# A change to a kernel

A Trainium2 kernel in Tile for eight cores. Each change is traced through the code before it is run; then its result is given, and at the end why.

## The reference

~~~python
import math
import jax, jax.numpy as jnp
from jax import lax
import numpy as np
D_MODEL = 1024
BATCH = 1
SEQ = 2048
DEPTH = 1
CHUNK = 64
Q_BLOCK = 128
EPS = 1e-6
FOX_HEADS = 8
FOX_HD = 64
FOX_W = FOX_HEADS * FOX_HD
MLA_HEADS = 8
MLA_NOPE = 64
MLA_ROPE = 32
MLA_V = 64
Q_LORA = 256
KV_LORA = 128
ROPE_THETA = 10000.0
MLA_W = MLA_HEADS * MLA_V
MIX_W = FOX_W + MLA_W
IN_SIZES = (FOX_W, FOX_W, FOX_W, FOX_HEADS, Q_LORA, KV_LORA, MLA_ROPE)
IN_COLS = int(sum(IN_SIZES))
IN_SPLITS = [int(s) for s in np.cumsum(IN_SIZES)[:-1]]
D_FF = 4 * D_MODEL
kernel_name = "hymba_fox_mla_sqrelu_block"
def _rmsnorm(x, g):
    xf = x.astype(jnp.float32)
    y = xf * lax.rsqrt(jnp.mean(xf * xf, axis=-1, keepdims=True) + EPS)
    return (y * g.astype(jnp.float32)).astype(x.dtype)
def _rope(x, pos):
    half = x.shape[-1] // 2
    inv = ROPE_THETA ** (-jnp.arange(half, dtype=jnp.float32) / half)
    ang = pos.astype(jnp.float32)[:, None] * inv[None, :]
    cos = jnp.cos(ang).astype(x.dtype)
    sin = jnp.sin(ang).astype(x.dtype)
    x1, x2 = x[..., :half], x[..., half:]
    return jnp.concatenate([x1 * cos - x2 * sin, x2 * cos + x1 * sin], axis=-1)
def _block_sweep(q, k, v, block_bias, scale):
    b, h, s, dk = q.shape
    nb = s // Q_BLOCK
    qb = q.reshape(b, h, nb, Q_BLOCK, dk).transpose(2, 0, 1, 3, 4)
    def one(args):
        i, qi = args
        logits = jnp.einsum('bhqd,bhkd->bhqk', qi, k).astype(jnp.float32) * scale
        probs = jax.nn.softmax(logits + block_bias(i), axis=-1)
        return jnp.einsum('bhqk,bhkd->bhqd', probs.astype(v.dtype), v)
    out = lax.map(one, (jnp.arange(nb), qb))
    return out.transpose(1, 2, 0, 3, 4).reshape(b, h, s, v.shape[-1])
def _hybrid_mixer(h, pos, w_in, b_f, g_q, w_q_up, g_kv, w_kv_up, w_o):
    b, s, _ = h.shape
    p = jnp.einsum('bsd,dc->bsc', h, w_in)
    fq, fk, fv, f_logit, q_lat, kv_lat, k_rope_raw = jnp.split(p, IN_SPLITS, axis=-1)
    kpos = jnp.arange(s)
    def heads(t, nh):
        return t.reshape(b, s, nh, -1).transpose(0, 2, 1, 3)
    fq, fk, fv = heads(fq, FOX_HEADS), heads(fk, FOX_HEADS), heads(fv, FOX_HEADS)
    log_f = jax.nn.log_sigmoid((f_logit + b_f).astype(jnp.float32))
    logcum = jnp.cumsum(log_f, axis=1).transpose(0, 2, 1)
    def fox_bias(i):
        start = i * Q_BLOCK
        cq = lax.dynamic_slice_in_dim(logcum, start, Q_BLOCK, axis=2)
        qpos = start + jnp.arange(Q_BLOCK)
        mask = kpos[None, :] <= qpos[:, None]
        return jnp.where(mask, cq[..., None] - logcum[:, :, None, :], -jnp.inf)
    o_fox = _block_sweep(fq, fk, fv, fox_bias, 1.0 / math.sqrt(FOX_HD))
    cq = jnp.einsum('bsr,rc->bsc', _rmsnorm(q_lat, g_q), w_q_up)
    cq = heads(cq, MLA_HEADS)
    q_mla = jnp.concatenate([cq[..., :MLA_NOPE], _rope(cq[..., MLA_NOPE:], pos)], axis=-1)
    ckv = jnp.einsum('bsr,rc->bsc', _rmsnorm(kv_lat, g_kv), w_kv_up)
    ckv = heads(ckv, MLA_HEADS)
    k_nope, v_mla = ckv[..., :MLA_NOPE], ckv[..., MLA_NOPE:]
    k_rope = _rope(k_rope_raw, pos)[:, None]
    k_mla = jnp.concatenate(
        [k_nope, jnp.broadcast_to(k_rope, (b, MLA_HEADS, s, MLA_ROPE))], axis=-1)
    def chunk_bias(i):
        qpos = i * Q_BLOCK + jnp.arange(Q_BLOCK)
        mask = (kpos // CHUNK)[None, :] <= (qpos // CHUNK)[:, None]
        return jnp.where(mask, jnp.float32(0.0), jnp.float32(-jnp.inf))[None, None]
    o_mla = _block_sweep(q_mla, k_mla, v_mla, chunk_bias,
                         1.0 / math.sqrt(MLA_NOPE + MLA_ROPE))
    o = jnp.concatenate([o_fox, o_mla], axis=1)
    o = o.transpose(0, 2, 1, 3).reshape(b, s, MIX_W)
    return jnp.einsum('bsc,cd->bsd', o, w_o)
def setup_float32(seed: int = 0) -> dict:
    key = jax.random.key(0)
    ks = jax.random.split(key, 16)
    L = DEPTH
    def w(k, shape, fan_in):
        return jax.random.normal(k, shape, jnp.float32) * fan_in ** -0.5
    def gain(k, shape):
        return 1.0 + 0.05 * jax.random.normal(k, shape, jnp.float32)
    return {
        "x": jax.random.normal(ks[0], (BATCH, SEQ, D_MODEL), jnp.float32),
        "g_mix": gain(ks[1], (L, D_MODEL)),
        "w_in": w(ks[2], (L, D_MODEL, IN_COLS), D_MODEL),
        "b_f": 3.0 + 0.5 * jax.random.normal(ks[3], (L, FOX_HEADS), jnp.float32),
        "g_q": gain(ks[4], (L, Q_LORA)),
        "w_q_up": w(ks[5], (L, Q_LORA, MLA_HEADS * (MLA_NOPE + MLA_ROPE)), Q_LORA),
        "g_kv": gain(ks[6], (L, KV_LORA)),
        "w_kv_up": w(ks[7], (L, KV_LORA, MLA_HEADS * (MLA_NOPE + MLA_V)), KV_LORA),
        "w_o": w(ks[8], (L, MIX_W, D_MODEL), MIX_W),
        "g_mlp": gain(ks[9], (L, D_MODEL)),
        "w_ff1": w(ks[10], (L, D_MODEL, D_FF), D_MODEL),
        "w_ff2": w(ks[11], (L, D_FF, D_MODEL), D_FF),
        "g_final": gain(ks[12], (D_MODEL,)),
    }
def reference_float32(x, g_mix, w_in, b_f, g_q, w_q_up, g_kv, w_kv_up, w_o,
              g_mlp, w_ff1, w_ff2, g_final):
    pos = jnp.arange(x.shape[1])
    for l in range(DEPTH):
        h = _rmsnorm(x, g_mix[l])
        x = x + _hybrid_mixer(h, pos, w_in[l], b_f[l], g_q[l], w_q_up[l],
                              g_kv[l], w_kv_up[l], w_o[l])
        h2 = _rmsnorm(x, g_mlp[l])
        u = jnp.einsum('bsd,df->bsf', h2, w_ff1[l])
        x = x + jnp.einsum('bsf,fd->bsd', jnp.square(jax.nn.relu(u)), w_ff2[l])
    return _rmsnorm(x, g_final)
_drawn_inputs = setup_float32
def setup_float32(seed=0):
    import zlib
    import numpy as np
    out = dict(_drawn_inputs(seed))
    spreads = {}
    factors = {'g_mix': 2.825, 'g_q': 8.0, 'g_kv': 8.0, 'g_mlp': 4.827}
    for name, (base, spread) in spreads.items():
        noise = np.random.default_rng([zlib.crc32(name.encode()), seed]).standard_normal(out[name].shape)
        drawn = base * np.exp(spread * noise) if base else spread * noise
        out[name] = __import__('jax').numpy.asarray(drawn.astype(out[name].dtype))
    for name, factor in factors.items():
        out[name] = (out[name] * factor).astype(out[name].dtype)
    return out
def setup_inputs():
    return {k: jnp.asarray(v).astype(jnp.bfloat16) for k, v in setup_float32(0).items()}
def reference(**inputs):
    out = reference_float32(**{k: v.astype(jnp.float32) for k, v in inputs.items()})
    return jax.tree.map(lambda v: v.astype(jnp.bfloat16), out)
~~~

## The kernel

This version passes the check below.

~~~python
from contextlib import ExitStack
import numpy as np
import concourse.bass as bass
from concourse import mybir
from concourse.replica_groups import get_cc_xor_peer_info
F32 = mybir.dt.float32
F16 = mybir.dt.float16
BF = mybir.dt.bfloat16
ALU = mybir.AluOpType
ACT = mybir.ActivationFunctionType
AX = mybir.AxisListType
GROUPS = [list(range(8))]
def input_shard_spec():
    return {}
def _consts():
    pos = np.arange(2048, dtype=np.float32)
    inv = (np.float32(10000.0) ** (-np.arange(16, dtype=np.float32) / np.float32(16))).astype(np.float32)
    ang = (pos[:, None] * inv[None, :]).astype(np.float32)
    cos, sin = np.cos(ang).astype(np.float32), np.sin(ang).astype(np.float32)
    c32 = np.concatenate([cos, cos], axis=1).T
    s32 = np.concatenate([sin, sin], axis=1).T
    csT = np.stack([np.tile(c32, (4, 1)), np.tile(s32, (4, 1))], axis=1).reshape(128, 4096)
    csR = np.concatenate([cos, cos, -sin, sin], axis=1).copy()
    ident = np.eye(128, dtype=np.float32)
    q = np.arange(128)[:, None]
    k = np.arange(128)[None, :]
    mf = np.where(k > q, -1e30, 0.0).astype(np.float32)
    mm = np.where((k // 64) > (q // 64), -1e30, 0.0).astype(np.float32)
    big = np.concatenate([ident, mf, mm], axis=1)
    a = np.arange(16) % 2 * 8 + np.arange(16) // 2
    U = (a[:, None] < a[None, :]).astype(np.float32)
    augf = np.zeros((33, 8, 2, 2, 128), np.float32)
    augf[0, :, 0], augf[1, :, 0] = -64.0, -1.0
    augf[2, :, 1], augf[3, :, 1] = 64.0, 1.0
    augf[32, :, 1] = -1.0
    augm = np.zeros((2, 8, 2, 2, 128), np.float32)
    augm[0, :, 1] = -1.0
    augm[1, :, 0, :, 0:64] = 1.0
    augm[1, :, 1, :, 64:128] = -60000.0
    augf, augm = (a.transpose(0, 2, 1, 3, 4) for a in (augf, augm))
    return csT, csR, big, U, augf.reshape(33, 4096), augm.reshape(2, 4096)
def kernel(tc, ins, outs):
    nc = tc.nc
    out = outs[0]
    csT, csR, big_np, U_np, augf_np, augm_np = _consts()
    with ExitStack() as es:
        def sb(name, bufs=1, **kw):
            return es.enter_context(tc.sbuf_pool(name=name, bufs=bufs, **kw))
        main = sb("main")
        qkp = tc.sbuf_pool(name="qk", bufs=1, side="right")
        qk = qkp.__enter__()
        ps = {
            n: es.enter_context(tc.psum_pool(name=f"ps_{n}", bufs=k)) for n, k in (("s", 2), ("g", 2), ("a", 2), ("m", 1), ("t", 1))
        }
        PE, POOL, DVE, ACTE = (getattr(mybir.EngineType, n) for n in ("PE", "Pool", "DVE", "Activation"))
        def pt(n, shape=(128, 512), dt=F32):
            return ps[n].tile(list(shape), dt, name=n)
        turn = [0]
        def pany():
            turn[0] += 1
            return pt("sga"[turn[0] % 3])
        qkf = qk.tile([128, 2, 8, 2, 128], F16, name="QKF")
        qkm = qk.tile([128, 2, 8, 2, 128], F16, name="QKM")
        QKF, QKM = (a[:].rearrange("p w r t i -> p r w t i") for a in (qkf, qkm))
        VALL = qk.tile([128, 8, 2, 2, 65], F16, name="VALL")
        FALL = main.tile([16, 128], F32, name="FALL")
        OTA = main.tile([128, 8, 128], F16, name="OTA")
        OTB = main.tile([128, 8, 128], F16, name="OTB")
        OT = [OTA, OTB]
        YA = nc.dram_tensor("ya", [8, 128, 1024], BF)
        ccs = ExitStack()
        cc = ccs.enter_context(
            tc.collective(
                replica_groups=GROUPS,
                sems=9,
                shared_outs=[qkf[0:64], qkm[0:96], VALL[:], FALL[:], OTA[:], OTB[:], YA[:, :, :]],
            )
        )
        def after(ins, dep):
            if dep is not None:
                tc.add_manual_dep(
                    ins.ins, dep.ins.name,
                    mybir.DependencyInfo(mybir.DependencyClass.Sync, mybir.DependencyReason.DATA), reason="paced load",
                )
        d_big = nc.inline_tensor(big_np.astype(mybir.dt.np(BF)), name="cbig")
        d_U = nc.inline_tensor(U_np, name="cU")
        d_csT = nc.inline_tensor(csT, name="ccsT")
        d_csR = nc.inline_tensor(csR, name="ccsR")
        d_augf = nc.inline_tensor(augf_np.astype(np.float16), name="caugf")
        d_augm = nc.inline_tensor(augm_np.astype(np.float16), name="caugm")
        p1 = tc.sbuf_pool(name="p1", bufs=1, side="right")
        p1c = p1.__enter__()
        bigc = main.tile([128, 384], BF, name="bigc")
        win = p1c.tile([128, 8, 1960], BF, name="win")
        win_d = ins["w_in"][0].rearrange("(k p) c -> p k c", p=128)
        xs = [main.tile([128, 1024], BF, name=f"x{t}") for t in range(2)]
        gall = p1c.tile([19, 128], BF, name="gall")
        nc.vector.memset(qkf[96:128], 0.0)
        nc.vector.memset(qkm[96:128], 0.0)
        pid = nc.scalar.partition_id()
        for t in range(2):
            nc.scalar.dma_start(out=xs[t][:], in_=ins["x"][0, bass.ds(pid * 128 + t * 1024, 128), :])
        nc.sync.dma_start(out=bigc[:], in_=d_big[:, :])
        nc.sync.dma_start(out=gall[0:8], in_=ins["g_mix"][0].rearrange("(k p) -> k p", p=128))
        nc.sync.dma_start(out=gall[8:10], in_=ins["g_q"][0].rearrange("(k p) -> k p", p=128))
        nc.sync.dma_start(out=gall[10:11], in_=ins["g_kv"][0].rearrange("(k p) -> k p", p=128))
        nc.sync.dma_start(out=gall[11:19], in_=ins["g_mlp"][0].rearrange("(k p) -> k p", p=128))
        nc.sync.dma_start(out=win[:, :, 1536:1960], in_=win_d[:, :, 1536:1960])
        csr = main.tile([128, 2, 64], F32, name="csr")
        cst = p1c.tile([128, 2, 2, 128], F32, name="cst")
        bf_ = main.tile([8, 1], F32, name="bf")
        bfh = main.tile([8, 1], BF, name="bfh")
        U = main.tile([16, 16], F32, name="U")
        gfin = main.tile([128, 1024], BF, name="gfin")
        pid_g = nc.gpsimd.partition_id()
        nc.gpsimd.dma_start(out=csr[:], in_=d_csR[:, :].rearrange("(t r) c -> r t c", t=2)[bass.ds(pid_g * 128, 128), :, :])
        nc.sync.dma_start(out=bfh[:], in_=ins["b_f"][0].rearrange("(k p) -> k p", p=1))
        for lo in (0, 256, 512, 768):
            nc.sync.dma_start(out=win[:, :, lo:lo + 256], in_=win_d[:, :, lo:lo + 256])
        nc.gpsimd.dma_start(
            out=cst[:].rearrange("p w t i -> p (w t) i"),
            in_=d_csT[:, :].rearrange("c (w r) -> c w r", w=4)[:, :, bass.ds(pid_g * 128, 128)],
        )
        wqr = p1c.tile([128, 2, 8, 96], BF, name="wqr")
        wkr = p1c.tile([128, 8, 2, 64], BF, name="wkr")
        wqn = p1c.tile([128, 2, 512], BF, name="wqn")
        wqp = p1c.tile([128, 2, 2, 256], BF, name="wqp")
        wkv = p1c.tile([128, 2, 8, 64], BF, name="wkv")
        nc.sync.dma_start(
            out=wqr[:].rearrange("p k h c -> p k (h c)"), in_=ins["w_q_up"][0].rearrange("(k p) c -> p k c", p=128)
        )
        nc.sync.dma_start(out=wkr[:].rearrange("p h w d -> p (h w d)"), in_=ins["w_kv_up"][0])
        nc.sync.dma_start(out=U[:], in_=d_U[:, :])
        nc.sync.dma_start(out=qkf[64:97].rearrange("p w r t i -> p (w r t i)"), in_=d_augf[:, :])
        for n, row in enumerate((96, 127)):
            nc.sync.dma_start(out=qkm[row:row + 1].rearrange("p w r t i -> p (w r t i)"), in_=d_augm[n:n + 1, :])
        nc.sync.dma_start(out=win[:, :, 1024:1536], in_=win_d[:, :, 1024:1536])
        idb = bigc[:, 0:128]
        maskf = bigc[:, 128:256]
        maskm = bigc[:, 256:384]
        id16 = main.tile([128, 128], F16, name="id16")
        gT = main.tile([128, 19], F32, name="gT")
        gm, glat, gml = gT[:, 0:8], gT[:, 8:11], gT[:, 11:19]
        mhalf = main.tile([128, 2], F32, name="mhalf")
        ones16 = main.tile([16, 128], F32, name="ones16")
        sV = p1c.tile([128, 8, 2, 2, 65], F16, name="sV")
        warm = p1c.tile([128, 512], BF, name="warm")
        wA = sb("wA")
        wo = wA.tile([128, 8, 1024], BF, name="wo")
        W1 = [wA.tile([128, 8, 1024], BF, name=f"W1_{c}") for c in range(3)]
        junk = p1c.tile([128, 1024], BF, name="junk")
        def rms(ss, n):
            r = main.tile([128, n], F32, name="rstd", bufs=4)
            nc.gpsimd.tensor_scalar(out=r[:], in0=ss[:], scalar1=1e-6, scalar2=None, op0=ALU.add)
            nc.gpsimd.tensor_tensor(out=r[:], in0=r[:], in1=mhalf[:, 0:n], op=ALU.pow)
            return r
        front = ExitStack()
        front.enter_context(tc.manual_schedule(engines={PE, POOL, DVE, ACTE}))
        nc.vector.memset(warm[:], 0.0)
        wp = pt("a")
        for i in range(10):
            nc.tensor.matmul(wp[:], warm[:, 0:128], warm[:], start=True, stop=True)
        nc.gpsimd.memset(mhalf[:], -0.5)
        nc.gpsimd.memset(ones16[:], 1.0)
        nc.gpsimd.memset(sV[:, :, :, :, 64:65], 1.0)
        nc.vector.tensor_copy(id16[:], idb)
        nc.scalar.preload_act_table_set("natural_log_exp_and_others")
        hT = p1c.tile([128, 8, 2, 128], F16, name="hT")
        gp = pt("m", (128, 19), BF)
        nc.tensor.transpose(gp[:], gall[:], bigc[0:19, 0:19])
        for i in range(4):
            nc.tensor.matmul(wp[:], warm[:, 0:128], warm[:], start=True, stop=True)
        for t in range(2):
            ss = main.tile([128, 1], F32, name="ss", bufs=4)
            nc.scalar.activation(junk[:], xs[t][:], ACT.Square, scale=1.0 / 32, accum_out=ss[:])
            r = rms(ss, 1)
            dr = p1c.tile([128, 128], F16, name="dr", bufs=2)
            nc.vector.tensor_scalar(out=dr[:], in0=idb, scalar1=r[:, 0:1], scalar2=None, op0=ALU.mult)
            if t == 0:
                nc.vector.tensor_copy(gT[:], gp[:])
            for e in range(2):
                tp = pt("sg"[e], (128, 4, 128))
                for k in range(4):
                    nc.tensor.matmul(
                        tp[:, k, :], xs[t][:, (e * 4 + k) * 128:(e * 4 + k + 1) * 128], dr[:], start=True, stop=True
                    )
                nc.vector.tensor_tensor(
                    out=hT[:, e * 4:e * 4 + 4, t, :], in0=tp[:],
                    in1=gm[:, e * 4:e * 4 + 4].unsqueeze(2).to_broadcast([128, 4, 128]), op=ALU.mult,
                )
        def hTk(k):
            return hT[:, k].rearrange("p t i -> p (t i)")
        latT = p1c.tile([128, 3, 2, 128], F16, name="latT")
        krT = p1c.tile([128, 2, 128], F16, name="krT")
        z = p1c.tile([8, 256], F32, name="z")
        lns = []
        def latents(t):
            pl = pt("a")
            for k in range(8):
                nc.tensor.matmul(pl[:, 0:424], hT[:, k, t, :], win[:, k, 1536:1960], start=(k == 0), stop=(k == 7))
            ss = main.tile([128, 2], F32, name="ss2", bufs=2)
            nc.scalar.activation(junk[:, 0:256], pl[:, 8:264], ACT.Square, scale=1.0 / 16, accum_out=ss[:, 0:1])
            nc.scalar.activation(
                junk[:, 256:384], pl[:, 264:392], ACT.Square, scale=float(128 ** -0.5), accum_out=ss[:, 1:2]
            )
            r = rms(ss, 2)
            ln = p1c.tile([128, 424], F16, name="ln", bufs=2)
            t1 = p1c.tile([128, 32], F32, name="t1", bufs=2)
            t2 = p1c.tile([128, 32], F32, name="t2", bufs=2)
            nc.vector.tensor_copy(ln[:, 416:424], pl[:, 0:8])
            nc.vector.tensor_tensor(out=t1[:], in0=pl[:, 392:424], in1=csr[:, t, 0:32], op=ALU.mult)
            nc.vector.tensor_tensor(out=t2[:, 0:16], in0=pl[:, 408:424], in1=csr[:, t, 32:48], op=ALU.mult)
            nc.vector.tensor_tensor(out=t2[:, 16:32], in0=pl[:, 392:408], in1=csr[:, t, 48:64], op=ALU.mult)
            nc.vector.tensor_tensor(out=ln[:, 384:416], in0=t1[:], in1=t2[:], op=ALU.add)
            nc.vector.tensor_scalar(out=ln[:, 0:256], in0=pl[:, 8:264], scalar1=r[:, 0:1], scalar2=None, op0=ALU.mult)
            nc.vector.tensor_scalar(out=ln[:, 256:384], in0=pl[:, 264:392], scalar1=r[:, 1:2], scalar2=None, op0=ALU.mult)
            lns.append(ln)
        def latents_T(t):
            ln = lns[t]
            tp = pt("t", (128, 4, 128), F16)
            nc.tensor.transpose(tp[0:40, 3, :], ln[:, 384:424], id16[:])
            for k in range(3):
                nc.tensor.transpose(tp[:, k, :], ln[:, k * 128:(k + 1) * 128], id16[:])
            nc.vector.tensor_scalar(
                out=z[:, t * 128:(t + 1) * 128], in0=tp[32:40, 3, :], scalar1=bf_[:, 0:1], scalar2=None, op0=ALU.add
            )
            nc.vector.tensor_copy(krT[64:96, t, :], tp[0:32, 3, :])
            nc.vector.tensor_tensor(
                out=latT[:, :, t, :], in0=tp[:, 0:3, :], in1=glat.unsqueeze(2).to_broadcast([128, 3, 128]), op=ALU.mult
            )
        def latk(k):
            return latT[:, k].rearrange("p t i -> p (t i)")
        sF = p1c.tile([64, 8, 512], F16, name="sF")
        def foxqk(w, cp):
            pq = pany()
            for j in range(2):
                lo = w * 512 + (cp * 2 + j) * 128
                for k in range(8):
                    nc.tensor.matmul(
                        pq[:, j * 256:(j + 1) * 256], win[:, k, lo:lo + 128], hTk(k), start=(k == 0), stop=(k == 7)
                    )
            pv = pq[:].rearrange("p (j f) -> p j f", j=2)
            dst = sF[:, cp * 4:cp * 4 + 4, w * 256:(w + 1) * 256].rearrange("p (j e) f -> p j e f", e=2)
            nc.scalar.copy(dst[:, :, 0, :], pv[0:64])
            nc.vector.tensor_copy(dst[:, :, 1, :], pv[64:128])
        def send_qk(dst, rows, src, w, sem):
            inc = cc.remote_dma_broadcast_einops(
                dst[0:rows, w].rearrange("p r t i -> p r (t i)"), src[0:rows, :, w * 256:(w + 1) * 256],
                remote_sem=cc.sems[sem], rearrange="R p S f -> S p R f",
            )
            cc.wait_inc(cc.sems[sem], inc, acquire=[dst[0:rows, w]])
        latents(0)
        latents(1)
        nc.vector.tensor_copy(bf_[:], bfh[:])
        foxqk(0, 0)
        latents_T(0)
        for k in range(2):
            pr = wqp[:, k].rearrange("p w (h c) -> p w h c", c=32)
            nc.vector.tensor_copy(pr[:, 0], wqr[:, k, :, 64:96])
            nc.vector.tensor_scalar(
                out=pr[:, 1, :, 0:16], in0=wqr[:, k, :, 80:96], scalar1=-1.0, scalar2=None, op0=ALU.mult
            )
            nc.vector.tensor_copy(pr[:, 1, :, 16:32], wqr[:, k, :, 64:80])
        foxqk(0, 1)
        latents_T(1)
        az = p1c.tile([8, 256], F32, name="az")
        lf = p1c.tile([8, 256], F32, name="lf")
        nc.vector.scalar_tensor_tensor(out=az[:], in0=z[:], scalar=-1.0, in1=z[:], op0=ALU.mult, op1=ALU.max)
        nc.scalar.activation(az[:], az[:], ACT.Exp, scale=-1.0)
        nc.scalar.activation(az[:], az[:], ACT.Ln, bias=1.0)
        nc.vector.scalar_tensor_tensor(out=lf[:], in0=z[:], scalar=0.0, in1=az[:], op0=ALU.min, op1=ALU.subtract)
        inc = cc.remote_dma_broadcast_einops(
            FALL[:], lf[:], remote_sem=cc.sems[0], rearrange="R S (t i) -> S (R t) i", sizes={"t": 2}
        )
        cc.wait_inc(cc.sems[0], inc, acquire=[FALL[:]])
        sM = p1c.tile([128, 8, 512], F16, name="sM")
        nc.gpsimd.tensor_copy(
            sM[64:96, :, 256:512], krT[64:96].rearrange("p t i -> p (t i)").unsqueeze(1).to_broadcast([32, 8, 256])
        )
        send_qk(qkf, 64, sF, 0, 1)
        foxqk(1, 0)
        for k in range(2):
            nc.scalar.copy(wqn[:, k].rearrange("p (h c) -> p h c", c=64), wqr[:, k, :, 0:64])
        foxqk(1, 1)
        nc.scalar.copy(wkv[:, 1], wkr[:, :, 1])
        nc.scalar.copy(wkv[:, 0], wkr[:, :, 0])
        send_qk(qkf, 64, sF, 1, 7)
        cs = main.tile([16, 128], F32, name="cs")
        nc.vector.tensor_tensor_scan(
            out=cs[:], data0=ones16[:], data1=FALL[:], initial=0.0, op0=ALU.mult, op1=ALU.add
        )
        def forget_rows():
            po = pt("m", (128, 1))
            nc.tensor.matmul(po[0:16, :], U[:], cs[:, 127:128], start=True, stop=True)
            off = main.tile([16, 1], F32, name="off")
            nc.vector.tensor_copy(off[:], po[0:16, :])
            nc.vector.tensor_scalar(out=cs[:], in0=cs[:], scalar1=off[:, 0:1], scalar2=8.0, op0=ALU.add, op1=ALU.mult)
            cp_ = main.tile([16, 2, 128], F16, name="cp")
            nc.vector.tensor_scalar(out=cp_[:, 0, :], in0=cs[:], scalar1=1.0 / 64, scalar2=None, op0=ALU.mult)
            nc.vector.scalar_tensor_tensor(
                out=cp_[:, 1, :], in0=cp_[:, 0, :], scalar=-64.0, in1=cs[:], op0=ALU.mult, op1=ALU.add
            )
            for w in range(2):
                for row, side in ((64 + w, 1), (66 + w, 0)):
                    nc.sync.dma_start(
                        out=qkf[row:row + 1, side].rearrange("p r t i -> p (r t) i"),
                        in_=cp_[:, w, :],
                    )
        for c in range(2):
            pq = pany()
            for w in range(2):
                for k in range(2):
                    nc.tensor.matmul(
                        pq[:, w * 256:(w + 1) * 256], wqp[:, k, w, c * 128:(c + 1) * 128], latk(k),
                        start=(k == 0), stop=(k == 1),
                    )
            tab = p1c.tile([128, 2, 256], F32, name="tab", bufs=2)
            nc.vector.tensor_tensor(
                out=tab[:], in0=pq[:].rearrange("p (w f) -> p w f", w=2), in1=cst[:].rearrange("p w t i -> p w (t i)"),
                op=ALU.mult,
            )
            for j in range(4):
                eng = nc.vector if j % 2 else nc.gpsimd
                eng.tensor_tensor(
                    out=sM[64:96, c * 4 + j, 0:256], in0=tab[j * 32:(j + 1) * 32, 0], in1=tab[j * 32:(j + 1) * 32, 1],
                    op=ALU.add,
                )
        forget_rows()
        for src in range(2):
            if src == 1:
                send_qk(qkm, 96, sM, 0, 2)
            for cp in range(2):
                pk = pany()
                for j in range(2):
                    c = cp * 2 + j
                    o = pk[:, j * 256:(j + 1) * 256]
                    if src == 0:
                        for k in range(2):
                            nc.tensor.matmul(o, wqn[:, k, c * 128:(c + 1) * 128], latk(k), start=(k == 0), stop=(k == 1))
                    else:
                        wk = wkv[:, 0, c * 2:c * 2 + 2].rearrange("p h d -> p (h d)")
                        nc.tensor.matmul(o, wk, latk(2), start=True, stop=True)
                pv = pk[:].rearrange("p (j f) -> p j f", j=2)
                dst = sM[0:64, cp * 4:cp * 4 + 4, src * 256:(src + 1) * 256].rearrange("p (j e) f -> p j e f", e=2)
                nc.scalar.copy(dst[:, :, 0, :], pv[0:64])
                if cp == 0:
                    nc.scalar.copy(dst[:, :, 1, :], pv[64:128])
                else:
                    nc.vector.tensor_copy(dst[:, :, 1, :], pv[64:128])
        send_qk(qkm, 96, sM, 1, 8)
        for t in range(2):
            pv = pany()
            for k in range(8):
                nc.tensor.matmul(pv[:], hT[:, k, t, :], win[:, k, 1024:1536], start=(k == 0), stop=(k == 7))
            nc.vector.tensor_copy(sV[:, :, 0, t, 0:64], pv[:].rearrange("p (h d) -> p h d", d=64))
            pv = pany()
            nc.tensor.matmul(pv[:], latT[:, 2, t, :], wkv[:, 1].rearrange("p h d -> p (h d)"), start=True, stop=True)
            nc.scalar.copy(sV[:, :, 1, t, 0:64], pv[:].rearrange("p (h d) -> p h d", d=64))
        inc = cc.remote_dma_broadcast_einops(
            VALL[:].rearrange("p r w t i -> p r (w t i)"),
            sV[:].rearrange("p r w t i -> p r (w t i)"),
            remote_sem=cc.sems[3],
            rearrange="R p S f -> S p R f",
        )
        cc.wait_inc(cc.sems[3], inc, acquire=[VALL[:]])
        front.close()
        p1.__exit__(None, None, None)
        wB = sb("wB", reuse_waits="tile")
        W1.append(wB.tile([128, 8, 1024], BF, name="W1_3"))
        W2 = [wB.tile([128, 8, 1024], BF, name=f"W2_{c}") for c in range(3)]
        gate = main.tile([1, 8], F16, name="gate")
        paced = [nc.gpsimd.tensor_copy(gate[:], VALL[0:1, 0, 0, 0, 0:8])] * 3
        def load(o, i):
            dma = nc.sync.dma_start(out=o, in_=i)
            after(dma, paced[-3])
            paced.append(dma)
        wo_d = ins["w_o"][0].rearrange("(a r d) c -> a d r c", a=2, d=64)
        w1_d = ins["w_ff1"][0].rearrange("(k p) f -> p k f", p=128)
        w2_d = ins["w_ff2"][0].rearrange("(k p) c -> p k c", p=128)
        for a in range(2):
            for r in range(0, 8, 4):
                load(wo[a * 64:(a + 1) * 64, r:r + 4], wo_d[a, :, r:r + 4])
        for c in range(4):
            for k in range(0, 8, 2):
                load(W1[c][:, k:k + 2], w1_d[:, k:k + 2, c * 1024:(c + 1) * 1024])
        for c in range(3):
            for k in range(0, 8, 2):
                load(W2[c][:, k:k + 2], w2_d[:, c * 8 + k:c * 8 + k + 2, :])
        load(gfin[:], ins["g_final"][:].partition_broadcast(128))
        att = sb("att", reuse_waits="tile")
        sO = [att.tile([128, 8, 128], F16, name=f"sO{t}") for t in range(2)]
        def tok(b):
            return b % 8, b // 8
        x1 = [att.tile([128, 1024], F32, name=f"x1_{t}") for t in range(2)]
        SC = (0.125, float(96 ** -0.5))
        order = [(0, 0), (0, 1), (0, 2), (0, 3), (0, 4), (0, 5), (1, 0), (1, 1), (1, 2), (1, 3), (0, 6), (1, 4), (0, 7),
                 (1, 5), (1, 6), (1, 7)]
        order += [(hd, b) for b in range(8, 16) for hd in range(2)]
        m16s, mxs, PTs, avs, o_sb = {}, {}, {}, {}, {}
        def s_unit(i, c):
            hd, b = order[i]
            QK = QKF if hd == 0 else QKM
            K = 128 if hd == 0 else 127
            R, t = tok(b)
            q = QK[0:K, R, 0, t, :]
            nch = b // 4 + 1
            if c == 0:
                m16s[i] = att.tile([128, 1], F16, name="m16", bufs=8)
                if nch > 1:
                    mxs[i] = att.tile([128, 4], F32, name="mx", bufs=8)
            n = min(4, b + 1 - c * 4)
            Rc, tc_ = tok(c * 4)
            s = pt("s")
            last = c == nch - 1
            if hd == 0:
                nc.tensor.matmul(
                    s[:, 0:n * 128], q, QK[0:K, Rc:Rc + n, 1, tc_, :], start=True, stop=not last, skip_group_check=True
                )
                if last:
                    nc.tensor.matmul(
                        s[:, (n - 1) * 128:n * 128], idb, maskf, start=False, stop=True, skip_group_check=True
                    )
            else:
                m = n - 1 if last else n
                if m:
                    nc.tensor.matmul(s[:, 0:m * 128], q, QK[0:K, Rc:Rc + m, 1, tc_, :], start=True, stop=True)
                if last:
                    nc.tensor.matmul(
                        s[:, m * 128:n * 128], QK[:, R, 0, t, :], QK[:, R, 1, t, :], start=True, stop=True
                    )
            dst = m16s[i][:, 0:1] if nch == 1 else mxs[i][:, c:c + 1]
            nc.vector.tensor_reduce(out=dst, in_=s[:, 0:n * 128], axis=AX.X, op=ALU.max)
            if last and nch > 1:
                nc.vector.tensor_reduce(out=m16s[i][:, 0:1], in_=mxs[i][:, 0:nch], axis=AX.X, op=ALU.max)
        def m_unit(i):
            hd, b = order[i]
            R, t = tok(b)
            tp = pt("m", (1, 128), F16)
            nc.tensor.transpose(tp[:], m16s[i][:], id16[:])
            nc.scalar.copy((QKF if hd == 0 else QKM)[96:97, R, 0, t, :], tp[:])
        def g_unit(i, g):
            hd, b = order[i]
            QK = QKF if hd == 0 else QKM
            R, t = tok(b)
            K = 128 if hd == 0 else 127
            q = QK[0:K, R, 0, t, :]
            n = min(4, b + 1 - g * 4)
            big = pt("g")
            for j in range(n):
                kb = g * 4 + j
                Rj, tj = tok(kb)
                o = big[:, j * 128:(j + 1) * 128]
                diag = kb == b
                if diag and hd == 1:
                    nc.tensor.matmul(o, QK[:, R, 1, t, :], QK[:, R, 0, t, :], start=True, stop=True)
                else:
                    nc.tensor.matmul(o, QK[0:K, Rj, 1, tj, :], q, start=True, stop=not diag)
                    if diag:
                        nc.tensor.matmul(o, maskf, idb, start=False, stop=True)
            PT = PTs[i, g] = qk.tile([128, 512], BF, name="PT", bufs=6)
            nc.scalar.activation(PT[:, 0:n * 128], big[:, 0:n * 128], ACT.Exp, scale=SC[hd])
        def a_unit(i, g):
            hd, b = order[i]
            R, t = tok(b)
            n = min(4, b + 1 - g * 4)
            if g == 0:
                avs[i] = pt("a", (128, 65))
            av = avs[i]
            PT = PTs.pop((i, g))
            for j in range(n):
                kb = g * 4 + j
                Rj, tj = tok(kb)
                nc.tensor.matmul(
                    av[:], PT[:, j * 128:(j + 1) * 128], VALL[:, Rj, hd, tj, :], start=(kb == 0), stop=(kb == b)
                )
            if g * 4 + n == b + 1:
                rec = att.tile([128, 1], F32, name="rec", bufs=4)
                nc.vector.reciprocal(rec[:], av[:, 64:65])
                if b not in o_sb:
                    o_sb[b] = att.tile([128, 128], F16, name="o", bufs=8)
                nc.vector.tensor_scalar(
                    out=o_sb[b][:, hd * 64:(hd + 1) * 64], in0=av[:, 0:64], scalar1=rec[:, 0:1], scalar2=None, op0=ALU.mult
                )
        def o_unit(b0):
            tp = pt("t", (128, 4, 128), F16)
            for j in range(4):
                nc.tensor.transpose(tp[:, j, :], o_sb[b0 + j][:], id16[:])
            R, t = tok(b0)
            nc.scalar.copy(sO[t][:, R:R + 4, :], tp[:])
        u2 = att.tile([128, 32, 128], BF, name="u2")
        def exchange_o(t):
            inc = cc.remote_dma_broadcast_einops(
                OT[t][:], sO[t][:], remote_sem=cc.sems[4 + t], rearrange="R p S f -> S p R f"
            )
            cc.wait_inc(cc.sems[4 + t], inc, acquire=[OT[t][:]])
        h2T = [att.tile([128, 8, 128], F16, name=f"h2T{t}") for t in range(2)]
        jk = att.tile([128, 1024], BF, name="jk")
        def proj_o(t, c):
            p = pt("s")
            for r in range(8):
                nc.tensor.matmul(p[:], OT[t][:, r, :], wo[:, r, c * 512:(c + 1) * 512], start=(r == 0), stop=(r == 7))
            nc.vector.tensor_tensor(
                out=x1[t][:, c * 512:(c + 1) * 512], in0=p[:], in1=xs[t][:, c * 512:(c + 1) * 512], op=ALU.add
            )
            if c == 0:
                return
            ss = main.tile([128, 1], F32, name="ss", bufs=4)
            nc.scalar.activation(jk[:], x1[t][:], ACT.Square, scale=1.0 / 32, accum_out=ss[:])
            r = rms(ss, 1)
            h2[t] = att.tile([128, 1024], F16, name="h2", bufs=1)
            (nc.vector if t else nc.gpsimd).tensor_scalar(out=h2[t][:], in0=x1[t][:], scalar1=r[:, 0:1], scalar2=None, op0=ALU.mult)
        h2 = {}
        def h2_T(t):
            tp = pt("t", (128, 8, 128), F16)
            for k in range(8):
                nc.tensor.transpose(tp[:, k, :], h2[t][:, k * 128:(k + 1) * 128], id16[:])
            nc.vector.tensor_tensor(
                out=h2T[t][:], in0=tp[:], in1=gml.unsqueeze(2).to_broadcast([128, 8, 128]), op=ALU.mult
            )
        def ff1(t, g, u2):
            p = pany()
            for j in range(4):
                f = g * 4 + j
                for k in range(8):
                    nc.tensor.matmul(
                        p[:, j * 128:(j + 1) * 128], W1[f // 8][:, k, (f % 8) * 128:(f % 8 + 1) * 128], h2T[t][:, k, :],
                        start=(k == 0), stop=(k == 7),
                    )
            r = att.tile([128, 512], F16, name="r", bufs=2)
            nc.scalar.activation(r[:], p[:], ACT.Relu)
            nc.gpsimd.tensor_tensor(
                out=u2[:, g * 4:(g + 1) * 4, :].rearrange("p a b -> p (a b)"), in0=r[:], in1=r[:], op=ALU.mult
            )
        def ff2_new(t):
            return dict(ss=main.tile([128, 4], F32, name="ssf", bufs=2), xg=att.tile([128, 1024], F32, name="xg"), n=0)
        def ff2(t, u2, lo, w, st):
            p = pany()
            for f in range(32):
                nc.tensor.matmul(
                    p[:, 0:w], u2[:, f, :], W2[f // 8][:, f % 8, lo:lo + w], start=(f == 0), stop=(f == 31)
                )
            xc = x1[t][:, lo:lo + w]
            nc.vector.tensor_tensor(out=xc, in0=p[:, 0:w], in1=xc, op=ALU.add)
            n = st["n"]
            nc.scalar.activation(jk[:, 0:w], xc, ACT.Square, scale=1.0 / 32, accum_out=st["ss"][:, n:n + 1])
            st["n"] = n + 1
            if lo + w < 1024:
                nc.vector.tensor_tensor(out=st["xg"][:, lo:lo + w], in0=xc, in1=gfin[:, lo:lo + w], op=ALU.mult)
            else:
                st["last"] = lo
        def finish(t, st):
            ss = main.tile([128, 1], F32, name="ss", bufs=4)
            nc.vector.tensor_reduce(out=ss[:], in_=st["ss"][:, 0:st["n"]], axis=AX.X, op=ALU.add)
            r = rms(ss, 1)
            y = att.tile([128, 1024], BF, name="y", bufs=1)
            lo = st["last"]
            nc.scalar.mul(y[:, 0:256], st["xg"][:, 0:256], r[:, 0:1])
            nc.vector.tensor_scalar(
                out=y[:, 256:lo], in0=st["xg"][:, 256:lo], scalar1=r[:, 0:1], scalar2=None, op0=ALU.mult
            )
            nc.vector.scalar_tensor_tensor(
                out=y[:, lo:], in0=x1[t][:, lo:], scalar=r[:, 0:1], in1=gfin[:, lo:], op0=ALU.mult, op1=ALU.mult
            )
            rows = out[0, t * 1024:(t + 1) * 1024, :].rearrange("(r p) f -> p r f", p=128)
            if t == 0:
                inc = cc.remote_dma_broadcast_einops(
                    YA[:, :, :].rearrange("r p f -> p r f"), y[:], remote_sem=cc.sems[6], repeat="R p f -> S p R f"
                )
                cc.wait_inc(cc.sems[6], inc, acquire=[YA[:, :, :]])
                nc.sync.dma_start(out=rows.rearrange("p r f -> r p f"), in_=YA[:, :, :])
                return
            nc.sync.dma_start(out=rows[:, 0, :], in_=y[:])
            got = W1[0]
            near, far = range(1, 4), range(4, 8)
            for arm in tc.SwitchCoreId([POOL]):
                rank = arm.logical % 8
                routes = {
                    r: get_cc_xor_peer_info(arm.logical - rank + r, r, node_id_4=arm.node_id_4) for r in range(1, 8)
                }
                if rank:
                    to = routes[rank]
                    c2.remote_dma(
                        got[:, rank, :], y[:], remote_sem=c2.sems[0 if rank in near else 1], pid=to.peer_pid,
                        routing_id=to.peer_routing_id, dma_engine_mask=to.peer_dma_mask,
                    )
                else:
                    c2.wait_entry_barrier(synchronizes=[got[:]])
                    for n, rs in enumerate((near, far)):
                        c2.wait_inc(
                            c2.sems[n], sum(bin(routes[r].peer_dma_mask).count("1") for r in rs),
                            acquire=[got[:, rs[0]:rs[-1] + 1, :]],
                        )
            for rs in (near, far):
                nc.sync.dma_start(out=rows[:, rs[0]:rs[-1] + 1, :], in_=got[:, rs[0]:rs[-1] + 1, :])
        back = ExitStack()
        back.enter_context(tc.manual_schedule(engines={PE}))
        units = [(i, g) for i, (hd, b) in enumerate(order) for g in range(b // 4 + 1)]
        first = {}
        for u, (i, g) in enumerate(units):
            first.setdefault(i, u)
        LEAD, MLEAD, LAG = 7, 2, 2
        n_s = n_m = 0
        todo = []
        done = set()
        for u in range(len(units) + LAG):
            while n_s < len(units) and n_s <= u + LEAD:
                s_unit(*units[n_s])
                n_s += 1
            while n_m < len(order) and first[n_m] <= u + MLEAD:
                m_unit(n_m)
                n_m += 1
            if u < len(units):
                g_unit(*units[u])
            if u >= LAG:
                i, g = units[u - LAG]
                a_unit(i, g)
                b = order[i][1]
                if g == b // 4:
                    done.add(order[i])
                    for b0 in range(0, 16, 4):
                        grp = {(hd, b0 + j) for hd in range(2) for j in range(4)}
                        if order[i] in grp and grp <= done and b0 < 12:
                            pend = (u + 2, b0)
                            todo.append(pend)
                    if order[i] == (1, 11):
                        todo.append((u + 3, "p0"))
                        todo.append((u + 6, "p1"))
                        todo.append((u + 12, "h"))
                        todo += [(u + 15 + 2 * f, ("f", f)) for f in range(6)]
            todo.sort(key=lambda e: e[0])
            while todo and todo[0][0] <= u:
                what = todo.pop(0)[1]
                if what == "p0":
                    proj_o(0, 0)
                elif what == "p1":
                    proj_o(0, 1)
                elif what == "h":
                    h2_T(0)
                elif isinstance(what, tuple):
                    ff1(0, what[1], u2)
                else:
                    o_unit(what)
                    if what == 4:
                        exchange_o(0)
        left = sorted(w[1] for _, w in todo)
        o_unit(12)
        exchange_o(1)
        qkp.__exit__(None, None, None)
        late = sb("late", side="right", reuse_waits="tile")
        W2.append(late.tile([128, 8, 1024], BF, name="W2_3"))
        for k in range(0, 8, 2):
            load(W2[3][:, k:k + 2], w2_d[:, 24 + k:24 + k + 2, :])
        for g in left + [6, 7]:
            ff1(0, g, u2)
        st0 = ff2_new(0)
        ff2(0, u2, 0, 512, st0)
        proj_o(1, 0)
        proj_o(1, 1)
        ff2(0, u2, 512, 512, st0)
        finish(0, st0)
        h2_T(1)
        for g in range(8):
            ff1(1, g, u2)
        ccs.close()
        with tc.collective(replica_groups=GROUPS, sems=2, shared_outs=[W1[0][:]]) as c2:
            st1 = ff2_new(1)
            ff2(1, u2, 0, 512, st1)
            ff2(1, u2, 512, 256, st1)
            ff2(1, u2, 768, 256, st1)
            finish(1, st1)
        back.close()
~~~

## The check

Each version is built for the chip and then run in the instruction-level simulator with its race detector on. The run must end, and the outputs must be finite and agree with the reference within bounds. A version can fail by a data race, a semaphore race, a deadlock, NaN or inf, wrong values, a read of memory that it has not written, or a refusal by the build. The simulator fills memory that was never written with NaN and refuses most reads of bytes that still belong to an earlier tile. Tile gives a tile its slot at its first write; tiles of one tag take their slots in the order in which the code first writes them, while other ready work may be reordered; a deadlock over slots is found when the kernel is built.

## Change 1, to the kernel above

~~~diff
--- before.py
+++ after.py
@@ -95,8 +95,9 @@
         win_d = ins["w_in"][0].rearrange("(k p) c -> p k c", p=128)
         xs = [main.tile([128, 1024], BF, name=f"x{t}") for t in range(2)]
         gall = p1c.tile([19, 128], BF, name="gall")
+        warm = p1c.tile([128, 512], BF, name="warm")
+        nc.vector.memset(warm[:], 0.0)
         nc.vector.memset(qkf[96:128], 0.0)
-        nc.vector.memset(qkm[96:128], 0.0)
         pid = nc.scalar.partition_id()
         for t in range(2):
             nc.scalar.dma_start(out=xs[t][:], in_=ins["x"][0, bass.ds(pid * 128 + t * 1024, 128), :])
@@ -144,7 +145,6 @@
         mhalf = main.tile([128, 2], F32, name="mhalf")
         ones16 = main.tile([16, 128], F32, name="ones16")
         sV = p1c.tile([128, 8, 2, 2, 65], F16, name="sV")
-        warm = p1c.tile([128, 512], BF, name="warm")
         wA = sb("wA")
         wo = wA.tile([128, 8, 1024], BF, name="wo")
         W1 = [wA.tile([128, 8, 1024], BF, name=f"W1_{c}") for c in range(3)]
@@ -156,7 +156,6 @@
             return r
         front = ExitStack()
         front.enter_context(tc.manual_schedule(engines={PE, POOL, DVE, ACTE}))
-        nc.vector.memset(warm[:], 0.0)
         wp = pt("a")
         for i in range(10):
             nc.tensor.matmul(wp[:], warm[:, 0:128], warm[:], start=True, stop=True)
@@ -164,11 +163,12 @@
         nc.gpsimd.memset(ones16[:], 1.0)
         nc.gpsimd.memset(sV[:, :, :, :, 64:65], 1.0)
         nc.vector.tensor_copy(id16[:], idb)
+        nc.vector.memset(qkm[96:128], 0.0)
         nc.scalar.preload_act_table_set("natural_log_exp_and_others")
         hT = p1c.tile([128, 8, 2, 128], F16, name="hT")
         gp = pt("m", (128, 19), BF)
         nc.tensor.transpose(gp[:], gall[:], bigc[0:19, 0:19])
-        for i in range(4):
+        for i in range(2):
             nc.tensor.matmul(wp[:], warm[:, 0:128], warm[:], start=True, stop=True)
         for t in range(2):
             ss = main.tile([128, 1], F32, name="ss", bufs=4)
@@ -249,6 +249,52 @@
                 remote_sem=cc.sems[sem], rearrange="R p S f -> S p R f",
             )
             cc.wait_inc(cc.sems[sem], inc, acquire=[dst[0:rows, w]])
+        def tok(b):
+            return b % 8, b // 8
+        SC = (0.125, float(96 ** -0.5))
+        order = [(0, 0), (0, 1), (0, 2), (0, 3), (0, 4), (0, 5), (1, 0), (1, 1), (1, 2), (1, 3), (0, 6), (1, 4), (0, 7),
+                 (1, 5), (1, 6), (1, 7)]
+        order += [(hd, b) for b in range(8, 16) for hd in range(2)]
+        m16s, mxs, PTs, avs, o_sb = {}, {}, {}, {}, {}
+        def s_unit(i, c):
+            hd, b = order[i]
+            QK = QKF if hd == 0 else QKM
+            K = 128 if hd == 0 else 127
+            R, t = tok(b)
+            q = QK[0:K, R, 0, t, :]
+            nch = b // 4 + 1
+            if c == 0:
+                m16s[i] = main.tile([128, 1], F16, name="m16", bufs=8)
+                if nch > 1:
+                    mxs[i] = main.tile([128, 4], F32, name="mx", bufs=8)
+            n = min(4, b + 1 - c * 4)
+            Rc, tc_ = tok(c * 4)
+            s = pt("s")
+            last = c == nch - 1
+            if hd == 0:
+                nc.tensor.matmul(
+                    s[:, 0:n * 128], q, QK[0:K, Rc:Rc + n, 1, tc_, :], start=True, stop=not last, skip_group_check=True
+                )
+                if last:
+                    nc.tensor.matmul(
+                        s[:, (n - 1) * 128:n * 128], idb, maskf, start=False, stop=True, skip_group_check=True
+                    )
+            else:
+                m = n - 1 if last else n
+                if m:
+                    nc.tensor.matmul(s[:, 0:m * 128], q, QK[0:K, Rc:Rc + m, 1, tc_, :], start=True, stop=True)
+                if last:
+                    nc.tensor.matmul(
+                        s[:, m * 128:n * 128], QK[:, R, 0, t, :], QK[:, R, 1, t, :], start=True, stop=True
+                    )
+            dst = m16s[i][:, 0:1] if nch == 1 else mxs[i][:, c:c + 1]
+            nc.vector.tensor_reduce(out=dst, in_=s[:, 0:n * 128], axis=AX.X, op=ALU.max)
+            if last and nch > 1:
+                nc.vector.tensor_reduce(out=m16s[i][:, 0:1], in_=mxs[i][:, 0:nch], axis=AX.X, op=ALU.max)
+        units = [(i, g) for i, (hd, b) in enumerate(order) for g in range(b // 4 + 1)]
+        first = {}
+        for u, (i, g) in enumerate(units):
+            first.setdefault(i, u)
         latents(0)
         latents(1)
         nc.vector.tensor_copy(bf_[:], bfh[:])
@@ -306,6 +352,23 @@
                         out=qkf[row:row + 1, side].rearrange("p r t i -> p (r t) i"),
                         in_=cp_[:, w, :],
                     )
+        for t in range(2):
+            pv = pany()
+            for k in range(8):
+                nc.tensor.matmul(pv[:], hT[:, k, t, :], win[:, k, 1024:1536], start=(k == 0), stop=(k == 7))
+            if t == 0:
+                forget_rows()
+            nc.vector.tensor_copy(sV[:, :, 0, t, 0:64], pv[:].rearrange("p (h d) -> p h d", d=64))
+            pv = pany()
+            nc.tensor.matmul(pv[:], latT[:, 2, t, :], wkv[:, 1].rearrange("p h d -> p (h d)"), start=True, stop=True)
+            nc.scalar.copy(sV[:, :, 1, t, 0:64], pv[:].rearrange("p (h d) -> p h d", d=64))
+        inc = cc.remote_dma_broadcast_einops(
+            VALL[:].rearrange("p r w t i -> p r (w t i)"),
+            sV[:].rearrange("p r w t i -> p r (w t i)"),
+            remote_sem=cc.sems[3],
+            rearrange="R p S f -> S p R f",
+        )
+        cc.wait_inc(cc.sems[3], inc, acquire=[VALL[:]])
         for c in range(2):
             pq = pany()
             for w in range(2):
@@ -319,13 +382,12 @@
                 out=tab[:], in0=pq[:].rearrange("p (w f) -> p w f", w=2), in1=cst[:].rearrange("p w t i -> p w (t i)"),
                 op=ALU.mult,
             )
+            qr = p1c.tile([128, 256], F16, name="qr", bufs=2)
+            nc.vector.tensor_tensor(out=qr[:], in0=tab[:, 0], in1=tab[:, 1], op=ALU.add)
             for j in range(4):
-                eng = nc.vector if j % 2 else nc.gpsimd
-                eng.tensor_tensor(
-                    out=sM[64:96, c * 4 + j, 0:256], in0=tab[j * 32:(j + 1) * 32, 0], in1=tab[j * 32:(j + 1) * 32, 1],
-                    op=ALU.add,
-                )
-        forget_rows()
+                nc.vector.tensor_copy(sM[64:96, c * 4 + j, 0:256], qr[j * 32:(j + 1) * 32])
+        s_unit(*units[0])
+        s_unit(*units[1])
         for src in range(2):
             if src == 1:
                 send_qk(qkm, 96, sM, 0, 2)
@@ -348,21 +410,8 @@
                 else:
                     nc.vector.tensor_copy(dst[:, :, 1, :], pv[64:128])
         send_qk(qkm, 96, sM, 1, 8)
-        for t in range(2):
-            pv = pany()
-            for k in range(8):
-                nc.tensor.matmul(pv[:], hT[:, k, t, :], win[:, k, 1024:1536], start=(k == 0), stop=(k == 7))
-            nc.vector.tensor_copy(sV[:, :, 0, t, 0:64], pv[:].rearrange("p (h d) -> p h d", d=64))
-            pv = pany()
-            nc.tensor.matmul(pv[:], latT[:, 2, t, :], wkv[:, 1].rearrange("p h d -> p (h d)"), start=True, stop=True)
-            nc.scalar.copy(sV[:, :, 1, t, 0:64], pv[:].rearrange("p (h d) -> p h d", d=64))
-        inc = cc.remote_dma_broadcast_einops(
-            VALL[:].rearrange("p r w t i -> p r (w t i)"),
-            sV[:].rearrange("p r w t i -> p r (w t i)"),
-            remote_sem=cc.sems[3],
-            rearrange="R p S f -> S p R f",
-        )
-        cc.wait_inc(cc.sems[3], inc, acquire=[VALL[:]])
+        for u in range(2, 5):
+            s_unit(*units[u])
         front.close()
         p1.__exit__(None, None, None)
         wB = sb("wB", reuse_waits="tile")
@@ -389,49 +438,7 @@
         load(gfin[:], ins["g_final"][:].partition_broadcast(128))
         att = sb("att", reuse_waits="tile")
         sO = [att.tile([128, 8, 128], F16, name=f"sO{t}") for t in range(2)]
-        def tok(b):
-            return b % 8, b // 8
         x1 = [att.tile([128, 1024], F32, name=f"x1_{t}") for t in range(2)]
-        SC = (0.125, float(96 ** -0.5))
-        order = [(0, 0), (0, 1), (0, 2), (0, 3), (0, 4), (0, 5), (1, 0), (1, 1), (1, 2), (1, 3), (0, 6), (1, 4), (0, 7),
-                 (1, 5), (1, 6), (1, 7)]
-        order += [(hd, b) for b in range(8, 16) for hd in range(2)]
-        m16s, mxs, PTs, avs, o_sb = {}, {}, {}, {}, {}
-        def s_unit(i, c):
-            hd, b = order[i]
-            QK = QKF if hd == 0 else QKM
-            K = 128 if hd == 0 else 127
-            R, t = tok(b)
-            q = QK[0:K, R, 0, t, :]
-            nch = b // 4 + 1
-            if c == 0:
-                m16s[i] = att.tile([128, 1], F16, name="m16", bufs=8)
-                if nch > 1:
-                    mxs[i] = att.tile([128, 4], F32, name="mx", bufs=8)
-            n = min(4, b + 1 - c * 4)
-            Rc, tc_ = tok(c * 4)
-            s = pt("s")
-            last = c == nch - 1
-            if hd == 0:
-                nc.tensor.matmul(
-                    s[:, 0:n * 128], q, QK[0:K, Rc:Rc + n, 1, tc_, :], start=True, stop=not last, skip_group_check=True
-                )
-                if last:
-                    nc.tensor.matmul(
-                        s[:, (n - 1) * 128:n * 128], idb, maskf, start=False, stop=True, skip_group_check=True
-                    )
-            else:
-                m = n - 1 if last else n
-                if m:
-                    nc.tensor.matmul(s[:, 0:m * 128], q, QK[0:K, Rc:Rc + m, 1, tc_, :], start=True, stop=True)
-                if last:
-                    nc.tensor.matmul(
-                        s[:, m * 128:n * 128], QK[:, R, 0, t, :], QK[:, R, 1, t, :], start=True, stop=True
-                    )
-            dst = m16s[i][:, 0:1] if nch == 1 else mxs[i][:, c:c + 1]
-            nc.vector.tensor_reduce(out=dst, in_=s[:, 0:n * 128], axis=AX.X, op=ALU.max)
-            if last and nch > 1:
-                nc.vector.tensor_reduce(out=m16s[i][:, 0:1], in_=mxs[i][:, 0:nch], axis=AX.X, op=ALU.max)
         def m_unit(i):
             hd, b = order[i]
             R, t = tok(b)
@@ -594,12 +601,8 @@
                 nc.sync.dma_start(out=rows[:, rs[0]:rs[-1] + 1, :], in_=got[:, rs[0]:rs[-1] + 1, :])
         back = ExitStack()
         back.enter_context(tc.manual_schedule(engines={PE}))
-        units = [(i, g) for i, (hd, b) in enumerate(order) for g in range(b // 4 + 1)]
-        first = {}
-        for u, (i, g) in enumerate(units):
-            first.setdefault(i, u)
         LEAD, MLEAD, LAG = 7, 2, 2
-        n_s = n_m = 0
+        n_s, n_m = 5, 0
         todo = []
         done = set()
         for u in range(len(units) + LAG):
~~~

### Trace

1. Hunks in order.
 - `warm` tile and its memset move up; the early `nc.vector.memset(qkm[96:128], 0.0)` goes.
 - The old `warm` tile and memset lines go.
 - `nc.vector.memset(qkm[96:128], 0.0)` returns after `nc.vector.tensor_copy(id16[:], idb)`; the second warm-up loop drops from 4 to 2.
 - `tok`, `SC`, `order`, `s_unit`, `units`, `first` move before `latents(0)`; tags `m16` and `mx` move from `att` to `main`.
 - The V projection and the VALL broadcast (sem 3) move ahead of the rotary loop, with `forget_rows()` inside trip t=0.
 - A new `qr` tile ([128, 256] F16, 2 bufs) with one add and four copies replaces four split adds; `s_unit(*units[0])` and `units[1]` follow.
 - The old V block goes; `units[2..4]` run after the last K send.
 - The old definitions go from the back; `n_s, n_m = 5, 0`.

2. `warm`. The writer `nc.vector.memset(warm[:], 0.0)` still precedes the first `nc.tensor.matmul(wp[:], warm[:, 0:128], warm[:], ...)`. Fewer warm-up matmuls alter only `wp`, which no one reads.

3. Does the move of the qkm memset change the order of writers to those rows? Rows 96..127 of `qkm` have these writers in the new code order. First, in the load section: `for n, row in enumerate((96, 127)): nc.sync.dma_start(out=qkm[row:row + 1]..., in_=d_augm[n:n + 1, :])`. Later, after `front.enter_context`, `nc.vector.memset(qkm[96:128], 0.0)`. Before the change the memset came first and the DMAs second. Both touch rows 96 and 127 in full (4096 F16 per row), so this is a write-after-write pair whose dependency follows code order: the memset waits for the two DMAs. There is no race, but the final content is zero in all 32 rows.

4. Does anything rewrite those rows afterwards? The sends use `send_qk(qkm, 96, ...)`, which covers rows 0..95. `m_unit` writes only `[96:97, R, 0, t, :]`, the query side (index 0), by `nc.scalar.copy`. `forget_rows` writes `qkf`. So qkm row 96 on the key side (index 1) stays 0 where `augm[0, :, 1] = -1.0` belonged, and row 127 stays 0 on both sides where 1.0 and -60000.0 belonged. The order matters only for `qkm`: for `qkf` the memset remains at the top, before the `qkf[64:97]` DMA, so its row 96 keeps -1.

5. Consequence in the MLA half. `g_unit` for hd=1 computes `nc.tensor.matmul(o, QK[0:K, Rj, 1, tj, :], q, ...)` with K=127. Row 96 contributes (key row) times (query row) = -1 × max when correct, now 0 × max = 0. The row maximum is no longer subtracted. On the diagonal, `QK[:, R, 1, t, :]` against `QK[:, R, 0, t, :]` uses 128 rows, and row 127 should add -60000 for keys 64..127 against queries 0..63; it now adds 0, so the chunk mask is gone too.

6. Is the missing maximum merely harmless to softmax? The size decides. `g_q` and `g_kv` are scaled by 8, so normalised latents have rms about 8; `w_q_up` and `w_kv_up` are scaled by fan_in to the power -0.5, leaving q and k_nope entries near 8. The 64-row nope dot product has spread about 8·8·8 = 512. The rope part has q near 8 and k near 2.8 over 32 rows, about 128. Together about 528, and `SC[1]` = 96^-0.5 ≈ 0.102 gives about 54. The exponential overflows fp32 above about 88.7, which is about 1.6 spreads: a few percent of all entries. Already in unit (1, 0), a 128×128 tile, many entries exceed it.

7. What does the overflow become? `nc.scalar.activation(PT..., ACT.Exp, scale=SC[hd])` gives +inf, meant for BF16 `PT`. In `a_unit` the ones column of VALL (`sV[:, :, :, :, 64:65]` = 1.0) would sum to inf; value columns would give ±inf, or NaN where signs differ. `nc.vector.reciprocal` of inf is 0, and inf × 0 would be NaN in `o_sb`. That would go through `o_unit`, the exchange and `proj_o` into every output column of the affected tokens.

8. Does the late memset create a cycle that stops the kernel earlier? The sync DMAs for rows 96 and 127 now wait on no memset; their source is `d_augm`. DVE waits for them once, behind the id16 copy. The sync queue ahead of them holds only loads into freshly made tiles. No DVE product of the front is needed there, so the wait ends.

9. Early score units. `order[0..3]` have b = 0..3, one unit each, and `order[4]` = (0, 4) has two, so `units[0..4]` are (0,0), (1,0), (2,0), (3,0), (4,0), all hd=0. They read qkf rows 0..63 (broadcasts on sems 1 and 7, acquired by `wait_inc`), one side of each of rows 64..67 (the `forget_rows` DMAs), the rest from `augf` and the memset. All are issued before. Query row 96 is still zero, as needed for a raw maximum, since no `m_unit` runs in the front. The loop then resumes at `units[5]` = (4, 1), filling `mx` column 1 before the final reduce over 2 columns. `n_s = 5` agrees.

10. Slots. Four `m16` tiles and one `mx` tile are live out of 8 each when the back starts; PSUM tag `s` has 2 slots, each freed by its `tensor_reduce`. `forget_rows` uses tag `m`, whose earlier user `gp` was read by the gT copy. In V trip t=0 the first `pv` waits for the DVE copy behind `forget_rows`, which needs only a different bank: no cycle.

11. Rotary `qr`. Both inputs of the add start at partition 0, and each copy has one SBUF input, legal with a shifted output start. The sum is the same value rounded to F16, as before.

12. Space. Back: main 15040, qk 26688, wA 65536, wB 65536, att 39040 bytes, 211840 of about 212,800. `m16` and `mx` only change pool, so the sum does not grow. Front: main 15040, qk 26688, wA 65536, p1 85632 including the 1024 of `qr`, 192896 in all, well below.

13. Weighing. Steps 3 to 7 give one fault on every schedule: the late memset erases the -1 row and the mask rows of `qkm`. The lost mask alone would give finite wrong values, but the lost maximum makes the exponentials overflow in the first MLA unit. The forecast is inf in `PT`, then NaN in the output.

Verdict before the run: it produces NaN or inf (chance of passing: 3 in 100).

### Result

The version produced NaN or inf.

~~~text
concourse.bass_interp.WorkerFailure: Worker process crashed during simulation: 1 (exit code 1), 2 (exit code 1), 3 (exit code 1), 4 (exit code 1), 5 (exit code 1), 6 (exit code 1), 7 (exit code 1), 8 (exit code 1)
Worker 1 raised bass_rust.NonfiniteError: dt.float32@g_768_set:[[512, 128], [1, 128]]_acted has 870 nonfinite elements, 5.31005859375%
(The other workers' errors are in this exception's `raised`, and on stderr.)
~~~

## Trying a fix

Steps 3 to 7 found this fault. The 870 nonfinite elements of 128×128, 5.31%, in a `g` tile's activation match step 6's few percent, likely in unit (1, 0). The `qkm` memset must precede both `d_augm` DMAs in code, so it returns beside the `qkf` memset.

~~~diff
--- before.py
+++ after.py
@@ -99,4 +99,5 @@
         nc.vector.memset(warm[:], 0.0)
         nc.vector.memset(qkf[96:128], 0.0)
+        nc.vector.memset(qkm[96:128], 0.0)
         pid = nc.scalar.partition_id()
         for t in range(2):
@@ -164,5 +165,4 @@
         nc.gpsimd.memset(sV[:, :, :, :, 64:65], 1.0)
         nc.vector.tensor_copy(id16[:], idb)
-        nc.vector.memset(qkm[96:128], 0.0)
         nc.scalar.preload_act_table_set("natural_log_exp_and_others")
         hT = p1c.tile([128, 8, 2, 128], F16, name="hT")
~~~

The two DMAs now follow the memset, so key row 96 holds -1 and row 127 holds the mask factors; the MLA maximum is subtracted again and the chunk mask works. The patch adds no tile and no bytes. The remaining risk is a fault that the overflow hid: a slot cycle would have stopped the build, so a wrong value in the early score units or the earlier V broadcast, or a fault in what runs after that exponential, is what could remain. Their operands appear to be ordered. Chance of passing: 90 in 100.

The patched version passed the check.

The pass confirms that the early `qkm` memset cures the fault, and shows nothing else failing in the simulator; the patched version was not run on a chip. It gives up one part of the change, the later place of that memset; `warm` still comes first. Another place is directly before the loop over rows 96 and 127. Neither that place nor each remaining hunk was tested alone.

## Why change 1 failed

Of two overlapping plain local writes to one tile, other than two TensorE writes, the one later in code order survives: Tile's dependency tracking makes it wait for the earlier one. The passing kernel was protected because its `qkm` memset stood above the two `d_augm` DMAs. A chip would be harmed too: the printed order erases the constants there as well, so neither the maximum nor the mask is applied; what its exponential and reciprocal then give was not run.

The trace in hindsight. The verdict was right, by the true cause. Steps 3 and 4 decided it; step 6 turned it from wrong values into overflow. Step 8 is false in "holds only loads into freshly made tiles": ahead of the row 96 and 127 DMAs sits `out=qkf[64:97]`, whose row 96 overlaps the early `memset(qkf[96:128], 0.0)` and so waits for DVE. That memset stands at the top, so the conclusion of no cycle holds. The early `s_unit` calls, the `qr` copies and the moved V block stand unchanged in the patched version, whose pass settles those doubts for the simulator. No second fault showed.

To carry over. When a memset that clears a row range is moved later, list every write, by DMA or by an engine, that touches bytes inside that range and whose values are read after the memset's new place, and check that each still comes after it in code order.
